# A change to a kernel

A Trainium2 kernel in Tile. Each change is traced through the code before it is run; then its result is given, and at the end why.

## The inputs

From the reference program:

~~~python
D_MODEL = 1024
BATCH = 1
SEQ = 2048
DEPTH = 1
HEAD_DIM = 64
CONV_WIDTH = D_MODEL // 2
CONV_GROUPS = CONV_WIDTH // HEAD_DIM
CONV_K = 3
LRU_WIDTH = D_MODEL
LRU_HEADS = LRU_WIDTH // HEAD_DIM
LRU_CONV_K = 4
LRU_C = 8.0
MIX_WIDTH = CONV_WIDTH + LRU_WIDTH
IN_COLS = 3 * CONV_WIDTH + 2 * LRU_WIDTH
D_FF = 4 * D_MODEL
EPS = 1e-6
kernel_name = "hymba_style_shortconv_rglru_block"
_drawn_inputs = setup_inputs
def setup_inputs(seed: int = 0) -> dict:
    key = jax.random.key(seed)
    ks = jax.random.split(key, 20)
    L = DEPTH
    nrm = jax.random.normal
    x = nrm(ks[0], (BATCH, SEQ, D_MODEL), jnp.float32)
    norm_mix_g = 1.0 + 0.02 * nrm(ks[1], (L, D_MODEL), jnp.float32)
    w_in = nrm(ks[2], (L, D_MODEL, IN_COLS), jnp.float32) * D_MODEL ** -0.5
    conv_w = nrm(ks[3], (L, CONV_K, CONV_WIDTH), jnp.float32) * CONV_K ** -0.5
    rnn_conv_w = nrm(ks[4], (L, LRU_CONV_K, LRU_WIDTH), jnp.float32) * LRU_CONV_K ** -0.5
    rnn_conv_b = 0.01 * nrm(ks[5], (L, LRU_WIDTH), jnp.float32)
    w_a = nrm(ks[6], (L, LRU_HEADS, HEAD_DIM, HEAD_DIM), jnp.float32) * HEAD_DIM ** -0.5
    b_a = 0.01 * nrm(ks[7], (L, LRU_WIDTH), jnp.float32)
    w_x = nrm(ks[8], (L, LRU_HEADS, HEAD_DIM, HEAD_DIM), jnp.float32) * HEAD_DIM ** -0.5
    b_x = 0.01 * nrm(ks[9], (L, LRU_WIDTH), jnp.float32)
    a_c = jax.random.uniform(ks[10], (L, LRU_WIDTH), jnp.float32, 0.9, 0.999)
    s = a_c ** (1.0 / LRU_C)
    lru_lambda = jnp.log(s) - jnp.log1p(-s)
    g_norm_conv = 1.0 + 0.02 * nrm(ks[11], (L, CONV_WIDTH), jnp.float32)
    g_norm_rnn = 1.0 + 0.02 * nrm(ks[12], (L, LRU_WIDTH), jnp.float32)
    w_out = nrm(ks[13], (L, MIX_WIDTH, D_MODEL), jnp.float32) * MIX_WIDTH ** -0.5
    norm_mlp_g = 1.0 + 0.02 * nrm(ks[14], (L, D_MODEL), jnp.float32)
    w_mlp_in = nrm(ks[15], (L, D_MODEL, D_FF), jnp.float32) * D_MODEL ** -0.5
    w_mlp_out = nrm(ks[16], (L, D_FF, D_MODEL), jnp.float32) * D_FF ** -0.5
    final_norm_g = 1.0 + 0.02 * nrm(ks[17], (D_MODEL,), jnp.float32)
    return {"x": x, "norm_mix_g": norm_mix_g, "w_in": w_in, "conv_w": conv_w,
            "rnn_conv_w": rnn_conv_w, "rnn_conv_b": rnn_conv_b,
            "w_a": w_a, "b_a": b_a, "w_x": w_x, "b_x": b_x,
            "lru_lambda": lru_lambda, "g_norm_conv": g_norm_conv,
            "g_norm_rnn": g_norm_rnn, "w_out": w_out, "norm_mlp_g": norm_mlp_g,
            "w_mlp_in": w_mlp_in, "w_mlp_out": w_mlp_out,
            "final_norm_g": final_norm_g}
def setup_inputs(seed=0):
    import zlib
    import numpy as np
    out = dict(_drawn_inputs(seed))
    spreads = {}
    factors = {'b_a': 28.086,
     'b_x': 21.869,
     'g_norm_conv': 82.129,
     'g_norm_rnn': 62.939,
     'norm_mlp_g': 13.776,
     'final_norm_g': 23.358}
    for name, (base, spread) in spreads.items():
        noise = np.random.default_rng([zlib.crc32(name.encode()), seed]).standard_normal(out[name].shape)
        drawn = base * np.exp(spread * noise) if base else spread * noise
        out[name] = __import__('jax').numpy.asarray(drawn.astype(out[name].dtype))
    for name, factor in factors.items():
        out[name] = (out[name] * factor).astype(out[name].dtype)
    return out
~~~

## The kernel

This version passes the check below.

~~~python
from contextlib import ExitStack
import concourse.bass as bass
import concourse.tile as tile
from concourse import mybir
from concourse._compat import with_exitstack
from concourse.masks import make_identity
F32 = mybir.dt.float32
F32R = mybir.dt.float32r
AF = mybir.ActivationFunctionType
ALU = mybir.AluOpType
MUL, ADD, SUB, MAX = ALU.mult, ALU.add, ALU.subtract, ALU.max
P = 128
SEQ = 2048
D = 1024
KD = D // P
TB = 512
NB = SEQ // TB
NT = TB // P
NLRU = 8
NCONV = 4
COL_B, COL_C, COL_V, COL_X, COL_G = 0, 512, 1024, 1536, 2560
DFF = 4096
NS = DFF // 512
EPS = 1e-6
SLOTS = 42
AHEAD = 1
OUT_AHEAD = 1
LEAD = 3
ROWS = [
    ("conv_w", 12),
    ("rnn_conv_w", 32),
    ("rnn_conv_b", 8),
    ("b_a", 8),
    ("b_x", 8),
    ("lru_lambda", 8),
    ("g_norm_conv", 4),
    ("g_norm_rnn", 8),
]
@with_exitstack
def block_kernel(
    ctx: ExitStack,
    tc: tile.TileContext,
    x,
    norm_mix_g,
    w_in,
    conv_w,
    rnn_conv_w,
    rnn_conv_b,
    w_a,
    b_a,
    w_x,
    b_x,
    lru_lambda,
    g_norm_conv,
    g_norm_rnn,
    w_out,
    norm_mlp_g,
    w_mlp_in,
    w_mlp_out,
    final_norm_g,
    out,
):
    nc = tc.nc
    V = nc.vector
    x = x[0]
    w_in = w_in[0]
    w_out = w_out[0]
    w1 = w_mlp_in[0]
    w2 = w_mlp_out[0]
    outf = out[0]
    cp = ctx.enter_context(tc.tile_pool(name="cp", bufs=1))
    hp = ctx.enter_context(tc.tile_pool(name="hp", bufs=2))
    tp = ctx.enter_context(tc.tile_pool(name="tp", bufs=SLOTS))
    sp = ctx.enter_context(tc.tile_pool(name="sp", bufs=4))
    psp = ctx.enter_context(
        tc.tile_pool(name="psp", bufs=4, space=bass.MemoryType.PSUM)
    )
    def temp(name, shape=(P, 2, TB), dt=F32):
        return tp.tile(list(shape), dt, tag="t", name=name)
    def psum(name, shape=(P, 2, TB)):
        return psp.tile(list(shape), F32, tag="ps", name=name)
    def small(name):
        return sp.tile([P, NT], F32, tag=name, name=name)
    def src_col(w, col):
        v = w[:, col : col + 256].rearrange("(k p) c -> p k c", p=P)
        return [v[:, 0:4, :], v[:, 4:8, :]], (P, 4, 256)
    def src_row(w, row):
        v = w[row : row + 256, :].rearrange("(j p) n -> p j n", p=P)
        return [v[:, 0:1, :], v[:, 1:2, :]], (P, 1, D)
    def src_quad(w, row):
        v = w[row : row + 512, :].rearrange("(h j p) n -> p h j n", p=P, j=2)
        return [
            v[:, i, :, 512 * c : 512 * c + 512] for i in range(2) for c in range(2)
        ], (P, 2, 512)
    units = []
    for b in range(NB):
        for pr in range(4):
            units.append(("x%d" % pr, src_col(w_in, COL_X + 256 * pr)))
            units.append(("g%d" % pr, src_col(w_in, COL_G + 256 * pr)))
        for pr in range(2):
            for nm, col in (("c", COL_C), ("v", COL_V), ("b", COL_B)):
                units.append((nm + str(pr), src_col(w_in, col + 256 * pr)))
        for pr in range(4):
            units.append(("oB%d" % pr, src_row(w_out, 512 + 256 * pr)))
        for pr in range(2):
            units.append(("oA%d" % pr, src_row(w_out, 256 * pr)))
        for g in range(2 * NS):
            units.append(("m%d" % g, src_col(w1, 256 * g)))
    raws = {}
    splits = {}
    cursor = [0]
    def load_tiles(srcs, shape, name):
        tiles = []
        for s in srcs:
            r = temp(name, shape)
            nc.sync.dma_start(r, s)
            tiles.append(r)
        return tiles
    def split_into(hi, lo, src, lo_engine=None):
        nc.scalar.copy(hi, src)
        (lo_engine or V).tensor_tensor(lo, src, hi.bitcast(F32), SUB)
    def load_unit(u):
        if u < len(units) and u not in raws and u not in splits:
            raws[u] = load_tiles(*units[u][1], "raw")
    def split_unit(u, lo_engine=None):
        if u >= len(units) or u in splits:
            return
        load_unit(u)
        shape = units[u][1][1]
        his, los = [], []
        for r in raws.pop(u):
            hi = temp("w_hi", shape, F32R)
            lo = temp("w_lo", shape, F32R)
            split_into(hi, lo, r, lo_engine)
            his.append(hi)
            los.append(lo)
        splits[u] = (his, los)
    def take(nm, ahead=AHEAD, lo_engine=None):
        u = cursor[0]
        assert units[u][0] == nm, (units[u][0], nm)
        cursor[0] += 1
        for v in range(u + 1, u + ahead + 1):
            load_unit(v)
        if ahead:
            load_unit(u + ahead + 1)
        for v in range(u + 1, u + ahead + 1):
            split_unit(v, lo_engine)
        return splits.pop(u)
    def passes(s, m):
        return [(s[0], m[0]), (s[0], m[1]), (s[1], m[0])]
    def mm_cols(ps, w, h, j, lo=0, hi=TB, ks=range(KD)):
        for k in ks:
            pl = passes(w, h)
            for i, (ws, hs) in enumerate(pl):
                nc.tensor.matmul(
                    ps[:, j, lo:hi],
                    ws[k // 4][:, k % 4, j * P : (j + 1) * P],
                    hs[:, k, lo:hi],
                    start=k == 0 and i == 0,
                    stop=k == KD - 1 and i == len(pl) - 1,
                )
    def col_unit(nm, h, ahead=AHEAD):
        w = take(nm, ahead)
        ps = psum("ps_" + nm[0])
        for ks in (range(4), range(4, KD)):
            for j in range(2):
                mm_cols(ps, w, h, j, ks=ks)
        return ps
    def mm_rows(ps, y, w, j, t, first, final):
        pl = passes(y, w)
        for i, (ys, ws) in enumerate(pl):
            for half in range(2):
                nc.tensor.matmul(
                    ps[:, half, :],
                    ys[:, j, t * P : (t + 1) * P],
                    ws[j][:, 0, half * 512 : (half + 1) * 512],
                    start=first and i == 0,
                    stop=final and i == len(pl) - 1,
                )
    ident = cp.tile([P, P], F32, name="ident")
    make_identity(nc, ident)
    ones = cp.tile([P, 1], F32, name="ones")
    nc.gpsimd.memset(ones, 1.0)
    xt = {}
    def load_x(b, ths=(0, 1)):
        for th in ths:
            for dh in range(2):
                r = temp("x")
                r0 = b * TB + th * 256
                nc.sync.dma_start(
                    r,
                    x[r0 : r0 + 256, dh * 512 : dh * 512 + 512].rearrange(
                        "(t p) d -> p t d", p=P
                    ),
                )
                xt[b, th, dh] = r
    def x_half(b, t, dh):
        return xt[b, t // 2, dh][:, t % 2, :]
    def gain(src):
        g = temp("gain", (P, D))
        nc.sync.dma_start(g, src[None, :].broadcast_to([P, D]))
        return g
    def load_gates():
        res = []
        for src in (w_a, w_x):
            r = temp("gate_raw", (P, NLRU, P))
            nc.gpsimd.memset(r, 0.0)
            sv = src[0].rearrange("(c e) i j -> e i c j", e=2)
            for e in range(2):
                nc.sync.dma_start(
                    r[64 * e : 64 * e + 64, :, 64 * e : 64 * e + 64], sv[e]
                )
            hi = temp("gate_hi", (P, NLRU, P), F32R)
            lo = temp("gate_lo", (P, NLRU, P), F32R)
            split_into(hi, lo, r, nc.gpsimd)
            res.append((hi, lo))
        return res
    load_x(0, (0,))
    gmix = gain(norm_mix_g[0])
    load_unit(0)
    load_x(0, (1,))
    load_unit(1)
    warm = cp.tile([P, 1], F32, name="warm")
    nc.scalar.activation(warm, ones, AF.Sqrt)
    nrows = sum(n for _, n in ROWS)
    prow = temp("prow", (P, P))
    srcs = dict(
        conv_w=conv_w[0].rearrange("k (c q) -> (k c) q", q=P),
        rnn_conv_w=rnn_conv_w[0].rearrange("k (c q) -> (k c) q", q=P),
        rnn_conv_b=rnn_conv_b.rearrange("o (c q) -> (o c) q", q=P),
        b_a=b_a.rearrange("o (c q) -> (o c) q", q=P),
        b_x=b_x.rearrange("o (c q) -> (o c) q", q=P),
        lru_lambda=lru_lambda.rearrange("o (c q) -> (o c) q", q=P),
        g_norm_conv=g_norm_conv.rearrange("o (c q) -> (o c) q", q=P),
        g_norm_rnn=g_norm_rnn.rearrange("o (c q) -> (o c) q", q=P),
    )
    off = {}
    o = 0
    for nm, n in ROWS:
        nc.sync.dma_start(prow[o : o + n, :], srcs[nm])
        off[nm] = o
        o += n
    def rstd_of(dst, v, n):
        a = small("rs_a")[:, :n]
        s = small("rs_s")[:, :n]
        q = small("rs_q")[:, :n]
        V.tensor_scalar(a, v, 1.0 / D, EPS, MUL, ADD)
        root = nc.scalar.activation(s, a, AF.Sqrt)
        V.reciprocal(s, s)
        if n == 1:
            V.scalar_tensor_tensor(q, s, a, s, MUL, MUL)
        else:
            V.tensor_mul(q, s, s)
            V.tensor_mul(q, q, a)
        V.tensor_scalar(q, q, -0.5, 1.5, MUL, ADD)
        V.tensor_mul(dst, s, q)
        return root.ins
    HALF = [slice(0, 512), slice(512, D)]
    def norm_tile(b, t, g, store=None):
        ss = small("ss")
        rs = small("rs")[:, 0:1]
        xs = temp("xs", (P, D))
        for i, sl in enumerate(HALF):
            nc.scalar.activation(
                xs[:, sl], x_half(b, t, i), AF.Square, accum_out=ss[:, i : i + 1]
            )
        V.tensor_add(ss[:, 0:1], ss[:, 0:1], ss[:, 1:2])
        root = rstd_of(rs, ss[:, 0:1], 1)
        for i, sl in enumerate(HALF):
            V.scalar_tensor_tensor(xs[:, sl], x_half(b, t, i), rs, g[:, sl], MUL, MUL)
            if store is not None:
                store(sl, xs)
        return xs, root
    def new_h():
        return (
            hp.tile([P, KD, TB], F32R, tag="h", name="h_hi"),
            hp.tile([P, KD, TB], F32R, tag="h", name="h_lo"),
        )
    def to_h(xs, h, t, parts=1):
        ps = psum("tps", (P, KD, P))
        for k in range(KD):
            nc.tensor.transpose(ps[:, k, :], xs[:, k * P : (k + 1) * P], ident)
        sl = slice(t * P, (t + 1) * P)
        w = KD // parts
        for i in range(parts):
            ks = slice(i * w, (i + 1) * w)
            hi = nc.scalar.copy(h[0][:, ks, sl], ps[:, ks, :])
            lo = V.tensor_sub(h[1][:, ks, sl], ps[:, ks, :], h[0][:, ks, sl].bitcast(F32))
        return hi.ins, lo.ins
    start_x = psum("start_x")
    with tc.manual_schedule(
        engines={nc.scalar.engine, nc.vector.engine, nc.tensor.engine}
    ):
        h = new_h()
        x01 = [norm_tile(0, t, gmix)[0] for t in range(2)]
        for t in range(2):
            to_h(x01[t], h, t)
        split_unit(0)
        w = take("x0", ahead=0)
        for j in range(2):
            mm_cols(start_x, w, h, j, 0, 256)
        x23 = [norm_tile(0, t, gmix)[0] for t in range(2, NT)]
        for t in range(2, NT):
            to_h(x23[t - 2], h, t)
        for j in range(2):
            mm_cols(start_x, w, h, j, 256, TB)
        split_unit(1)
    gates = load_gates()
    split_unit(2, nc.gpsimd)
    prm = cp.tile([P, nrows], F32, name="prm")
    pps = psum("pps", (P, P))
    nc.tensor.transpose(pps[:, :nrows], prow[:nrows, :], ident[:nrows, :nrows])
    V.tensor_copy(prm, pps[:, :nrows])
    def par(nm, i):
        return prm[:, off[nm] + i : off[nm] + i + 1]
    lam = prm[:, off["lru_lambda"] : off["lru_lambda"] + 8]
    L8 = [P, NLRU]
    l_neg = cp.tile(L8, F32, name="l_neg")
    l_abs = cp.tile(L8, F32, name="l_abs")
    l_u = cp.tile(L8, F32, name="l_u")
    l_d = cp.tile(L8, F32, name="l_d")
    l_w = cp.tile(L8, F32, name="l_w")
    l_w2 = cp.tile(L8, F32, name="l_w2")
    l_s = cp.tile(L8, F32, name="l_s")
    sp4 = cp.tile(L8, F32, name="sp4")
    sp8 = cp.tile(L8, F32, name="sp8")
    V.tensor_scalar(l_neg, lam, -1.0, 0.0, MUL, MAX)
    V.scalar_tensor_tensor(l_abs, l_neg, 2.0, lam, MUL, ADD)
    nc.scalar.activation(l_u, l_abs, AF.Exp, scale=-1.0)
    V.tensor_scalar(l_d, l_u, 2.0, None, ADD)
    V.reciprocal(l_d, l_d)
    V.tensor_mul(l_w, l_u, l_d)
    V.tensor_mul(l_w2, l_w, l_w)
    V.tensor_scalar(l_s, l_w2, 2.0 / 15, 2.0 / 13, MUL, ADD)
    for n in (11, 9, 7, 5, 3, 1):
        V.tensor_mul(l_s, l_s, l_w2)
        V.tensor_scalar(l_s, l_s, 2.0 / n, None, ADD)
    V.tensor_mul(l_s, l_s, l_w)
    V.tensor_add(l_s, l_s, l_neg)
    V.tensor_scalar(sp4, l_s, -4.0, None, MUL)
    V.tensor_scalar(sp8, l_s, -8.0, None, MUL)
    halo = cp.tile([P, NLRU, 3], F32, name="halo")
    haloc = cp.tile([P, NCONV, 2], F32, name="haloc")
    state = cp.tile([P, NLRU, 1], F32, name="state")
    nc.gpsimd.memset(halo, 0.0)
    nc.gpsimd.memset(haloc, 0.0)
    nc.gpsimd.memset(state, 0.0)
    def split_y(y, nm, c0):
        hi = temp("y_hi", dt=F32R)
        lo = temp("y_lo", dt=F32R)
        for j in range(2):
            g = par(nm, c0 + j)
            nc.scalar.activation(hi[:, j, :], y[:, j, :], AF.Copy, scale=g)
            V.scalar_tensor_tensor(
                lo[:, j, :], y[:, j, :], g, hi[:, j, :].bitcast(F32), MUL, SUB
            )
        return (hi, lo)
    def add_sq(acc, y, q, first):
        if first:
            nc.gpsimd.tensor_tensor(acc, y, y, MUL)
        else:
            nc.gpsimd.tensor_tensor(q, y, y, MUL)
            nc.gpsimd.tensor_tensor(acc, acc, q, ADD)
    def stats(acc, n, nm):
        nc.gpsimd.tensor_tensor(acc[:, 0, :], acc[:, 0, :], acc[:, 1, :], ADD)
        ps = psum("sps", (P, NT))
        for t in range(NT):
            nc.tensor.matmul(
                ps[:, t : t + 1],
                acc[:, 0, t * P : (t + 1) * P],
                ones,
                start=True,
                stop=True,
            )
        ss = small("ys_" + nm)
        V.tensor_scalar(ss, ps, float(D) / n, None, MUL)
        r = small("yr_" + nm)
        rstd_of(r, ss, NT)
        return r
    def lru_conv(pr, h, first=False):
        c0 = 2 * pr
        psx = start_x if first else col_unit("x%d" % pr, h)
        xr_in = temp("xr_in", (P, 2, TB + 3))
        nc.scalar.copy(xr_in[:, :, 0:3], halo[:, c0 : c0 + 2, :])
        nc.scalar.copy(xr_in[:, :, 3:], psx)
        nc.gpsimd.tensor_copy(halo[:, c0 : c0 + 2, :], xr_in[:, :, TB : TB + 3])
        xr = temp("xr")
        for j in range(2):
            c = c0 + j
            V.tensor_scalar(
                xr[:, j, :],
                xr_in[:, j, 0:TB],
                par("rnn_conv_w", c),
                par("rnn_conv_b", c),
                MUL,
                ADD,
            )
            for k in range(1, 4):
                V.scalar_tensor_tensor(
                    xr[:, j, :],
                    xr_in[:, j, k : k + TB],
                    par("rnn_conv_w", 8 * k + c),
                    xr[:, j, :],
                    MUL,
                    ADD,
                )
        xr_hl = (temp("xr_hi", dt=F32R), temp("xr_lo", dt=F32R))
        split_into(*xr_hl, xr)
        return xr, xr_hl
    def lru_gelu(pr, h):
        psg = col_unit("g%d" % pr, h)
        g = temp("g")
        s = temp("s")
        nc.scalar.copy(g, psg)
        nc.scalar.activation(s, psg, AF.Square)
        V.tensor_scalar(s, s, 0.044715, 1.0, MUL, ADD)
        V.tensor_mul(s, s, g)
        return g, s
    def lru_scan(pr, xrs, gs, acc):
        c0 = 2 * pr
        xr, xr_hl = xrs
        g, s = gs
        r = temp("r")
        gi = temp("gi")
        for j in range(2):
            c = c0 + j
            pr_ = psum("psri")
            for half, wg in enumerate(gates):
                pl = passes(wg, xr_hl)
                for i, (ws, xsrc) in enumerate(pl):
                    nc.tensor.matmul(
                        pr_[:, half, :],
                        ws[:, c, :],
                        xsrc[:, j, :],
                        start=i == 0,
                        stop=i == len(pl) - 1,
                    )
            nc.scalar.activation(r[:, j, :], pr_[:, 0, :], AF.Sigmoid, bias=par("b_a", c))
            nc.scalar.activation(gi[:, j, :], pr_[:, 1, :], AF.Sigmoid, bias=par("b_x", c))
        nc.gpsimd.tensor_tensor(gi, gi, xr, MUL)
        v = temp("v")
        for j in range(2):
            c = c0 + j
            nc.scalar.activation(v[:, j, :], r[:, j, :], AF.Tanh, scale=sp4[:, c : c + 1])
        nc.scalar.activation(s, s, AF.Tanh, scale=0.7978845608028654)
        for j in range(2):
            c = c0 + j
            nc.scalar.activation(r[:, j, :], r[:, j, :], AF.Exp, scale=sp8[:, c : c + 1])
        V.scalar_tensor_tensor(v, r, 1.0, v, ADD, MUL)
        V.tensor_scalar(r, v, 1.0, None, ADD)
        V.scalar_tensor_tensor(v, v, 2.0, v, ADD, MUL)
        nc.scalar.activation(v, v, AF.Sqrt, scale=-1.0)
        V.tensor_mul(gi, gi, v)
        for j in range(2):
            c = c0 + j
            V.tensor_tensor_scan(
                v[:, j, :], r[:, j, :], gi[:, j, :], state[:, c, :], MUL, ADD
            )
        nc.gpsimd.tensor_copy(state[:, c0 : c0 + 2, :], v[:, :, TB - 1 : TB])
        V.scalar_tensor_tensor(s, s, 1.0, g, ADD, MUL)
        y = temp("y")
        V.scalar_tensor_tensor(y, v, 0.5, s, MUL, MUL)
        add_sq(acc, y, s, pr == 0)
        return y
    def conv_c(pr, h):
        psc = col_unit("c%d" % pr, h)
        gc = temp("gc")
        nc.scalar.copy(gc, psc)
        return gc
    def conv_v(pr, h, gc):
        c0 = 2 * pr
        psv = col_unit("v%d" % pr, h)
        cv = temp("cv", (P, 2, TB + 2))
        nc.scalar.copy(cv[:, :, 0:2], haloc[:, c0 : c0 + 2, :])
        V.tensor_mul(cv[:, :, 2:], psv, gc)
        nc.gpsimd.tensor_copy(haloc[:, c0 : c0 + 2, :], cv[:, :, TB : TB + 2])
        u = temp("u")
        for j in range(2):
            c = c0 + j
            V.tensor_scalar(u[:, j, :], cv[:, j, 0:TB], par("conv_w", c), None, MUL)
            for k in range(1, 3):
                V.scalar_tensor_tensor(
                    u[:, j, :],
                    cv[:, j, k : k + TB],
                    par("conv_w", 4 * k + c),
                    u[:, j, :],
                    MUL,
                    ADD,
                )
        return u
    def conv_b(pr, h, acc, u):
        psb = col_unit("b%d" % pr, h)
        y = temp("y")
        V.tensor_mul(y, psb, u)
        add_sq(acc, y, u, pr == 0)
        return y
    class Quad:
        ORDER = (1, 7, 2, 5, 6, 3, 4)
        def __init__(self, sg):
            self.sg = sg
            self.zz = [None, None]
            self.ready = {}
        def load(self):
            raw = load_tiles(*src_quad(w2, 512 * self.sg), "w2")
            self.b11, self.b12, self.b21, self.b22 = raw
        def lhs(self, i):
            za, zb = self.zz
            a11, a21 = za[:, :, 0:256], za[:, :, 256:512]
            if zb is not None:
                a12, a22 = zb[:, :, 0:256], zb[:, :, 256:512]
            tt = nc.gpsimd.tensor_tensor
            if i == 1:
                return a11
            if i == 2:
                return a12
            if i == 4:
                return a22
            if i == 7:
                self.s = temp("s23", (P, 2, 2, 256))
                tt(self.s[:, 0], a11, a21, SUB)
                return self.s[:, 0]
            if i == 5:
                tt(a21, a21, a22, ADD)
                return a21
            if i == 6:
                tt(self.s[:, 1], a21, a11, SUB)
                return self.s[:, 1]
            if i == 3:
                tt(a12, a12, self.s[:, 1], SUB)
                return a12
        def rhs(self, i):
            tt = nc.gpsimd.tensor_tensor
            if i == 1:
                return self.b11
            if i == 2:
                return self.b21
            if i == 3:
                return self.b22
            if i == 7:
                t3 = temp("t3")
                tt(t3, self.b22, self.b12, SUB)
                return t3
            if i == 5:
                tt(self.b12, self.b12, self.b11, SUB)
                return self.b12
            if i == 6:
                self.t2 = temp("t2")
                tt(self.t2, self.b22, self.b12, SUB)
                return self.t2
            if i == 4:
                tt(self.b21, self.b21, self.t2, SUB)
                return self.b21
        def prepare(self, i):
            z = temp("z_hl", (P, 2, 2, 256), F32R)
            split_into(z[:, 0], z[:, 1], self.lhs(i))
            hi = temp("w_hi", dt=F32R)
            lo = temp("w_lo", dt=F32R)
            split_into(hi, lo, self.rhs(i))
            self.ready[i] = ((z[:, 0], z[:, 1]), (hi, lo))
        def multiply(self, i, acc):
            z, w = self.ready.pop(i)
            ps = psum("pso")
            pl = passes(z, w)
            for t in range(2):
                for p in range(2):
                    for n, (zs, ws) in enumerate(pl):
                        nc.tensor.matmul(
                            ps[:, t, :],
                            zs[:, p, t * P : (t + 1) * P],
                            ws[:, p, :],
                            start=p == 0 and n == 0,
                            stop=p == 1 and n == len(pl) - 1,
                        )
            if i in (1, 5, 6, 7) and self.sg == 0:
                nc.scalar.copy(acc[i], ps)
            else:
                V.tensor_add(acc[i], ps, acc[i])
    for b in range(NB):
        accA = accB = None
        ysB, ysA = [], []
        xr = lru_conv(0, h, b == 0)
        accB = temp("accB")
        for pr in range(4):
            gs = lru_gelu(pr, h)
            if pr < 3:
                nxt = lru_conv(pr + 1, h)
            else:
                nxt = conv_c(0, h)
            ysB.append(lru_scan(pr, xr, gs, accB))
            xr = nxt
        accA = temp("accA")
        load_x(b)
        u = conv_v(0, h, xr)
        ysA.append(conv_b(0, h, accA, u))
        gc = conv_c(1, h)
        u = conv_v(1, h, gc)
        rB = stats(accB, D, "B")
        ysA.append(conv_b(1, h, accA, u))
        po = [psum("po") for _ in range(NT)]
        for pr in range(4):
            w = take("oB%d" % pr, ahead=OUT_AHEAD)
            y = split_y(ysB[pr], "g_norm_rnn", 2 * pr)
            for t in range(NT):
                for j in range(2):
                    mm_rows(po[t], y, w, j, t, pr == 0 and j == 0, pr == 3 and j == 1)
        for t in range(NT):
            for dh in range(2):
                xv = x_half(b, t, dh)
                V.scalar_tensor_tensor(xv, po[t][:, dh], rB[:, t : t + 1], xv, MUL, ADD)
        rA = stats(accA, 512, "A")
        gmlp = gain(norm_mlp_g[0])
        po = [psum("po") for _ in range(NT)]
        ws = [take("oA0", ahead=2, lo_engine=nc.gpsimd), take("oA1", ahead=0)]
        ys = [split_y(ysA[pr], "g_norm_conv", 2 * pr) for pr in range(2)]
        h2 = new_h()
        xs = None
        for t in range(NT):
            for pr in range(2):
                for j in range(2):
                    mm_rows(po[t], ys[pr], ws[pr], j, t, pr == 0 and j == 0, pr == 1 and j == 1)
            for dh in range(2):
                xv = x_half(b, t, dh)
                V.scalar_tensor_tensor(xv, po[t][:, dh], rA[:, t : t + 1], xv, MUL, ADD)
            prev = xs
            xs, root = norm_tile(b, t, gmlp)
            if t:
                with tc.issue_after(root):
                    to_h(prev, h2, t - 1)
        quads = [Quad(sg) for sg in range(NS)]
        def square(g, ps):
            zz = temp("zz")
            nc.scalar.activation(zz, ps, AF.Relu)
            nc.scalar.activation(zz, zz, AF.Square)
            quads[g // 2].zz[g % 2] = zz
        quads[0].load()
        w = take("m0", ahead=0)
        ps = psum("psz")
        mm_cols(ps, w, h2, 0, 0, 256)
        mm_cols(ps, w, h2, 1, 0, 256, range(4))
        last_act, last_dve = to_h(xs, h2, NT - 1, 2)
        mm_cols(ps, w, h2, 1, 0, 256, range(4, KD))
        for j in range(2):
            mm_cols(ps, w, h2, j, 256, TB)
        c = cursor[0]
        with tc.issue_after(last_act), tc.issue_after(last_dve):
            split_unit(c)
            load_unit(c + 1)
        square(0, ps)
        acc = {1: temp("acc1"), 5: temp("acc5"), 6: temp("acc6"), 7: temp("acc7")}
        acc[2] = xt[b, 0, 0]
        acc[3] = xt[b, 0, 1]
        acc[4] = xt[b, 1, 0]
        seq = [("m", 1)]
        for sg in range(NS):
            nxt = [("m", g) for g in (2 * sg + 2, 2 * sg + 3) if g < 2 * NS]
            seq += nxt[:1] + [("p", sg, i) for i in Quad.ORDER[:4]]
            seq += nxt[1:] + [("p", sg, i) for i in Quad.ORDER[4:]]
        prods = [n for n, it in enumerate(seq) if it[0] == "p"]
        done = 0
        for n, it in enumerate(seq):
            while done < len(prods) and prods[done] <= n + LEAD:
                _, sg, i = seq[prods[done]]
                za, zb = quads[sg].zz
                if za is None or (zb is None and i not in (1, 7)):
                    break
                quads[sg].prepare(i)
                done += 1
                if i == 6 and sg + 1 < NS:
                    quads[sg + 1].load()
            if it[0] == "m":
                g = it[1]
                ps = col_unit("m%d" % g, h2, ahead=0)
                square(g, ps)
                c = cursor[0]
                if g + 1 < 2 * NS or b + 1 < NB:
                    split_unit(c)
                    load_unit(c + 1)
                if b + 1 < NB and g == 2 * NS - 2:
                    load_x(b + 1)
                    gmix = gain(norm_mix_g[0])
                if b + 1 < NB and g == 2 * NS - 1:
                    xsn = [norm_tile(b + 1, t, gmix)[0] for t in range(2)]
                    h = new_h()
            else:
                _, sg, i = it
                quads[sg].multiply(i, acc)
                if b + 1 < NB and sg == NS - 1:
                    if i in (1, 7):
                        to_h(xsn[0 if i == 1 else 1], h, 0 if i == 1 else 1)
                        xsn.append(norm_tile(b + 1, 2 if i == 1 else 3, gmix)[0])
                    if i in (2, 5):
                        to_h(xsn[2 if i == 2 else 3], h, 2 if i == 2 else 3)
                    if i == 6:
                        split_unit(cursor[0] + 1)
                        gates = load_gates()
        gfin = gain(final_norm_g)
        x12, x21, x22 = xt[b, 0, 1], xt[b, 1, 0], xt[b, 1, 1]
        x11 = xt[b, 0, 0]
        V.tensor_add(acc[6], acc[6], acc[1])
        nc.gpsimd.tensor_tensor(x11, x11, acc[1], ADD)
        V.tensor_add(acc[5], acc[5], acc[6])
        V.tensor_add(x12, x12, acc[5])
        nc.gpsimd.tensor_tensor(x22, x22, acc[5], ADD)
        V.tensor_add(x22, x22, acc[7])
        V.tensor_add(acc[7], acc[7], acc[6])
        V.tensor_add(x21, x21, acc[7])
        for t in range(NT):
            r0 = b * TB + t * P
            q = nc.gpsimd if b + 1 < NB else nc.sync
            def store(sl, o):
                q.dma_start(outf[r0 : r0 + P, sl], o[:, sl])
            norm_tile(b, t, gfin, store)
_INS = ["x", "norm_mix_g", "w_in", "conv_w", "rnn_conv_w", "rnn_conv_b", "w_a", "b_a",
        "w_x", "b_x", "lru_lambda", "g_norm_conv", "g_norm_rnn", "w_out", "norm_mlp_g",
        "w_mlp_in", "w_mlp_out", "final_norm_g"]
_OUTS = [((1, 2048, 1024), "float32")]
def kernel(**inputs):
    import numpy as _np
    import concourse.bacc as _bacc
    import concourse.tile as _tile
    from concourse import mybir as _mybir
    from concourse.bass_utils import run_bass_kernel_spmd as _run
    nc = _bacc.Bacc("TRN2", target_bir_lowering=False, num_devices=1)
    arrays, args = {}, []
    for name in _INS:
        a = _np.ascontiguousarray(inputs[name])
        arrays[f"in_{name}_dram"] = a
        args.append(nc.dram_tensor(f"in_{name}_dram", a.shape, _mybir.dt.from_np(a.dtype), kind="ExternalInput").ap())
    for i, (shape, dtype) in enumerate(_OUTS):
        dt = _mybir.dt.from_np(_np.dtype(dtype))
        args.append(nc.dram_tensor(f"out_{i}_dram", shape, dt, kind="ExternalOutput").ap())
    with _tile.TileContext(nc) as tc:
        block_kernel(tc, *args)
    r = _run(nc, [arrays], core_ids=[0])
    return r.results[0]["out_0_dram"]
~~~

## The check

Each version is built for the chip and then run in the instruction-level simulator with its race detector on. The run must end, and the outputs must be finite and agree with the reference within bounds. A version can fail by a data race, a semaphore race, a deadlock, NaN or inf, wrong values, a read of memory that it has not written, or a refusal by the build. The simulator fills memory that was never written with NaN and refuses most reads of bytes that still belong to an earlier tile. Tile gives a tile its slot at its first write; tiles of one tag take their slots in the order in which the code first writes them, while other ready work may be reordered; a deadlock over slots is found when the kernel is built.

## Change 1, to the kernel above

~~~diff
--- before.py
+++ after.py
@@ -23,6 +23,7 @@
 NS = DFF // 512
 EPS = 1e-6
 SLOTS = 42
+WSLOTS = 12
 AHEAD = 1
 OUT_AHEAD = 1
 LEAD = 3
@@ -70,13 +71,16 @@
     outf = out[0]
     cp = ctx.enter_context(tc.tile_pool(name="cp", bufs=1))
     hp = ctx.enter_context(tc.tile_pool(name="hp", bufs=2))
-    tp = ctx.enter_context(tc.tile_pool(name="tp", bufs=SLOTS))
+    tp = ctx.enter_context(tc.tile_pool(name="tp", bufs=SLOTS - WSLOTS))
+    wp = ctx.enter_context(tc.tile_pool(name="wp", bufs=WSLOTS))
     sp = ctx.enter_context(tc.tile_pool(name="sp", bufs=4))
     psp = ctx.enter_context(
         tc.tile_pool(name="psp", bufs=4, space=bass.MemoryType.PSUM)
     )
     def temp(name, shape=(P, 2, TB), dt=F32):
         return tp.tile(list(shape), dt, tag="t", name=name)
+    def wtile(name, shape, dt=F32):
+        return wp.tile(list(shape), dt, tag="w", name=name)
     def psum(name, shape=(P, 2, TB)):
         return psp.tile(list(shape), F32, tag="ps", name=name)
     def small(name):
@@ -109,10 +113,10 @@
     raws = {}
     splits = {}
     cursor = [0]
-    def load_tiles(srcs, shape, name):
+    def load_tiles(srcs, shape, name, new):
         tiles = []
         for s in srcs:
-            r = temp(name, shape)
+            r = new(name, shape)
             nc.sync.dma_start(r, s)
             tiles.append(r)
         return tiles
@@ -121,7 +125,7 @@
         (lo_engine or V).tensor_tensor(lo, src, hi.bitcast(F32), SUB)
     def load_unit(u):
         if u < len(units) and u not in raws and u not in splits:
-            raws[u] = load_tiles(*units[u][1], "raw")
+            raws[u] = load_tiles(*units[u][1], "raw", wtile)
     def split_unit(u, lo_engine=None):
         if u >= len(units) or u in splits:
             return
@@ -129,8 +133,8 @@
         shape = units[u][1][1]
         his, los = [], []
         for r in raws.pop(u):
-            hi = temp("w_hi", shape, F32R)
-            lo = temp("w_lo", shape, F32R)
+            hi = wtile("w_hi", shape, F32R)
+            lo = wtile("w_lo", shape, F32R)
             split_into(hi, lo, r, lo_engine)
             his.append(hi)
             los.append(lo)
@@ -501,7 +505,7 @@
             self.zz = [None, None]
             self.ready = {}
         def load(self):
-            raw = load_tiles(*src_quad(w2, 512 * self.sg), "w2")
+            raw = load_tiles(*src_quad(w2, 512 * self.sg), "w2", temp)
             self.b11, self.b12, self.b21, self.b22 = raw
         def lhs(self, i):
             za, zb = self.zz
~~~

### Trace

1. Hunks in the diff's order:
 - A constant `WSLOTS = 12`.
 - Pool `tp` drops from 42 to 30 slots (tag `t`), and a new pool `wp` has 12 slots.
 - A helper `wtile` uses tag `w` in `wp`.
 - `load_tiles` takes an allocator argument `new`.
 - `load_unit` passes `wtile`, so unit raws (two per unit) go to `wp`.
 - `split_unit` makes `w_hi` and `w_lo` with `wtile` (four per unit).
 - `Quad.load` passes `temp`, so its four `w2` tiles stay in `tp`.
 No PSUM tag, index or matmul operand changes.

2. Space, names and operands. Weight tiles are (P,4,256) or (P,1,1024), 4096 bytes per partition, while a `t` slot must hold `xr_in` at 2*515*4 = 4120. Twelve slots move to a tag whose largest tile is smaller, so the total does not grow. Both callers of `load_tiles` pass four arguments after unpacking. dtypes and engines are unchanged: ACT copies hi, VectorE or GpSimd subtracts lo, all in SBUF. These places close.

3. Does the start fit 12 `w` slots? `load_unit(0)` and `load_unit(1)` hold 4. `split_unit(0)` adds 4, making 8; its raws go, leaving 6. `split_unit(1)` brings 10 at most. `split_unit(2, nc.gpsimd)` adds raw 2 and split 4, but by then x0's four are last read by the `start_x` matmuls, which are earlier in the code. It closes.

4. Steady trip: `take` at u with ahead=1. Splits of u hold 4, raws of u+1 hold 2, raws of u+2 hold 2, and splits of u+1 need 4. That is 12, exactly the pool, and the first pair of u+1 also frees a raw before the second pair. Splits of u-1 are released by matmuls that are earlier in the code. A middle trip, x1 (u=2): 4+2+2+4 = 12. The MLP trips with `split_unit(c)` then `load_unit(c + 1)` come to the same 12. The last block and the next block's x0/g0 give 4+2+4, then 2 more raws. These close.

5. Does `tp` at 30 suffice?
 - LRU trip: gates 4, accB 1, ysB 2, current xr set 3, next set 4, g and s 2, r/gi/v 3, y 1, together 20.
 - Last quad: x and acc 8, w2 4, zz 2, s23 and t3 2, next x 4, gmix 1, xsn 2, one product's set 3, together 26. Earlier prepared sets are released by multiplies that do not need the tile being allocated, so a wait there ends.
 No fault is seen in `tp`.

6. The exceptional trip: `take("oA0", ahead=2, lo_engine=nc.gpsimd)`. On entry, `take("oB3")` with ahead 1 has loaded oA1 and split oA0. The calls now are `load_unit(oA1)` (already raw), `load_unit(m0)`, then `load_unit(u + ahead + 1)`, which is m1, then splits of oA1 and m0. First-write order in tag `w` is therefore m0 raw x2, m1 raw x2, then oA1 hi0, lo0, hi1, lo1, then m0's four.

7. Slot count for that order:
 - oB3 splits 4, oA0 splits 4, oA1 raws 2, m0 raws 2: 12. The m1 raws wait for oB3's matmuls, which are earlier in the code, so the four come back.
 - With m1 raws: oA0 4, oA1 raws 2, m0 raws 2, m1 raws 2 = 10.
 - oA1 hi0 and lo0: 12. Raw 0 is then free: 11.
 - oA1 hi1: 12. `lo1` needs a thirteenth, since raw 1 is read by the very subtract that writes lo1.

8. Question: can any of the twelve be released before lo1 is written? The m0 raws are read by m0's splits, whose tiles come after lo1 in the tag. The m1 raws are read by m1's split, later still. hi0, lo0 and hi1 of oA1 are read by the matmuls of all four t. Only the four oA0 splits remain. Their readers are `mm_rows(po[t], ys[pr], ws[pr], j, t, ...)` with pr=0 for t = 0..3. Those matmuls do not read oA1, and ready work may be reordered, so at first sight t=1, 2, 3 could run their pr=0 part ahead of t=0's pr=1 part and free oA0.

9. That escape must be tested against PSUM tag `ps`, with 4 slots. `po = [psum("po") for _ in range(NT)]` only declares; slots are given at first write. In the loop the first writes are: t=0, po[0]; t=1, po[1], then `to_h(prev, h2, t - 1)` whose `ps = psum("tps", ...)` is written by transposes; t=2, po[2], then the next tps; t=3, po[3]. The order in the tag is po0, po1, tps0, po2, tps1, po3, tps2. So po[2] may not get its slot before tps0 is first written.

10. What does tps0 need? Its transposes read `xs` of t=0, from `norm_tile(b, 0, gmlp)`. That reads `x_half(b, 0, dh)` after `V.scalar_tensor_tensor(xv, po[t][:, dh], rA[:, t : t + 1], xv, MUL, ADD)`. This evacuation follows the whole group of po[0], including the pr=1 matmuls with `ws[1]`. For j=1 those read both hi1 and lo1 of oA1.

11. The cycle closes. lo1 of oA1 waits for a `w` slot. The only releasable slots are oA0's splits, and every one of them (hi and lo, j=0 and j=1) is read for t=2 and t=3. The po[2] matmul waits behind tps0 in tag `ps`. tps0 waits for xs of t=0, which waits for po[0] complete, which waits for lo1. Reordering of other ready work breaks no edge, since every edge is data, a slot or tag order.

12. Was this absent before? In the single tag of 42 slots the same trip needs 14 for these weights at the worst count (oA0 4, raws 6, oA1 splits 4), and the other tiles at that point are ysA 2, y_hi/y_lo 4, x 4, gmlp, acc and xs, well short of 28. The partition removes that slack and gives the weights exactly the ahead=1 figure of step 4.

13. Remaining places. `take("oA1", ahead=0)` allocates nothing. No access loses its ordering, because Tile still tracks every tile, so no race or stale read is introduced.

14. Weighing: the ahead=2 trip in block 0 needs a thirteenth slot while oA0's release lies behind oA1's lo1 through tps0. It holds on every schedule that keeps the first-write order of a tag, and it is met when the slots are assigned, before any value is computed. The forecast is a deadlock over slots found at build.

Verdict before the run: it deadlocks (chance of passing: 5 in 100).

### Result

The version deadlocked.

~~~text
DeadlockException: Deadlock detected!
Tile w_lo_1822 (needed by I-1824, InstTensorTensor from kernel.py::125) is waiting for a slot of tag 'w' of pool 'wp' (bufs=12); all of that tag's slots are held by raw_1712, raw_1809, raw_1811, raw_1813, raw_1815, w_hi_1714, w_hi_1718, w_hi_1817, w_hi_1821, w_lo_1715, w_lo_1719, w_lo_1818.
If the tiles on a line above must be live at the same time, raise bufs= for their tag or give some of them another tag.
  line 736, in kernel: with _tile.TileContext(nc) as tc:
~~~

## Trying a fix

Steps 6 to 11 found this. w_lo_1822 is oA1's second lo. Holders: oA0's w_hi_1714, w_lo_1715, w_hi_1718, w_lo_1719; oA1's raw_1712, w_hi_1817, w_lo_1818, w_hi_1821; m0's raw_1809, raw_1811; m1's raw_1813, raw_1815. The m1 loads must follow oA1's splits.

~~~diff
--- before.py
+++ after.py
@@ -615,5 +615,8 @@
         gmlp = gain(norm_mlp_g[0])
         po = [psum("po") for _ in range(NT)]
-        ws = [take("oA0", ahead=2, lo_engine=nc.gpsimd), take("oA1", ahead=0)]
+        ws = [
+            take("oA0", ahead=1, lo_engine=nc.gpsimd),
+            take("oA1", ahead=1, lo_engine=nc.gpsimd),
+        ]
         ys = [split_y(ysA[pr], "g_norm_conv", 2 * pr) for pr in range(2)]
         h2 = new_h()
~~~

The oA1 splits now follow only the m0 raws: 4 + 2 + 2 + 4 = 12 once oB3 is released. The m1 raws then bring 10 back to 12, and m0's splits wait for oA0, whose matmuls need no later weight tile. Unit m0 is still split before its take. The risk is a second deadlock hidden in `tp` at 30; a recount of the last two quads reaches about 27, so passing is likely. Chance of passing: 88 in 100.

The patched version passed the check.

The run confirms that 12 `w` slots and 30 `tp` slots suffice in this order; the patched version was not run on a chip. The patch cures the fault and gives up loading m1 before oA1's splits. "4 + 2 + 2 + 4 = 12": the first raw is freed before the second pair, so the peak is 11. "must follow oA1's splits": a thirteenth slot would also have given that tile room.

## Why change 1 failed

The rule that decides is the stated one that Tile gives a slot at the first write, in code order within a tag. The message lists the holders; the chain through tag `ps` that keeps oA0 there is not printed and remains the likely reason. Before the change, one tag of 42 slots supplied the room.

On a chip. The build stops while the instructions are being ordered, so no program exists and nothing reaches a chip.

The trace in hindsight. Steps 7 to 11 decided it; step 7's holders match the message tile for tile.

False steps:
- Step 4, "That is 12, exactly the pool": the first raw is freed before the second pair, so the peak is 4+1+2+4 = 11. The same holds for the x1 trip, given there as 12.
- Step 3, "adds 4, making 8": `split_unit(0)` frees its first raw before its second pair, so the peak is 3+4 = 7.
- Step 4, MLP trips "come to the same 12": they reach 4+4+2 = 10.
- Step 4, x0/g0 "give 4+2+4, then 2 more raws": by the same release the peak is 4+1+4 = 9, then 4+4+2 = 10.
- Step 12, "needs 14 for these weights at the worst count": lo1 needs 13 (4+5+4). If oA0 were never released, m0's splits would raise the trip to 15.
- Step 12, "exactly the ahead=1 figure of step 4": that figure is 11.

The patched version keeps 30 slots in `tp` and passes, which bears out step 5's finding of no fault there.

To carry over. When tiles move from a shared tag to a smaller one of their own, count live slots at every first write in the new tag, the call with the largest lookahead (`ahead=2` here) included, and follow what must happen before the oldest tile is released, through the first-write order of other tags too.
